# A change to a kernel

A Trainium2 kernel in raw Bass. Each change is traced through the code before it is run; then its result is given, and at the end why.

## The inputs

From the reference program:

~~~python
D_MODEL = 1024
BATCH = 1
SEQ = 512
DEPTH = 1
DEC_BATCH = 8
DEC_SEQ = 1
PAST_LEN = 2048
PAGE_SIZE = 128
HEAD_DIM = 64
MIX_WIDTH = D_MODEL
SGU_GROUPS = (MIX_WIDTH // 2) // HEAD_DIM
ATT_HEADS = (MIX_WIDTH // 2) // HEAD_DIM
SGU_WIDTH = SGU_GROUPS * HEAD_DIM
ATT_WIDTH = ATT_HEADS * HEAD_DIM
PROJ_COLS = 2 * SGU_WIDTH + 3 * ATT_WIDTH
CHUNK = 128
BLOCK = 128
DILATED_PATTERNS = ((128, 1), (512, 4), (2048, 16))
MAX_WINDOW = 2048
ROPE_THETA = 10000.0
N_EXPERT_GROUPS = 4
EXPERTS_PER_GROUP = 8
N_EXPERTS = N_EXPERT_GROUPS * EXPERTS_PER_GROUP
EXPERT_TOP_K = 2
D_EXPERT = 128
EPS = 1e-6
kernel_name = "hybrid_sgu_dilated_attn_hmoe_step"
_drawn_inputs = setup_inputs
def setup_inputs(seed: int = 0) -> dict:
    key = jax.random.key(seed)
    ks = jax.random.split(key, 20)
    f32 = jnp.float32
    nrm = lambda k, shape, scale: jax.random.normal(k, shape, f32) * scale
    buf = min(MAX_WINDOW, PAST_LEN)
    return {
        "x_prompt": nrm(ks[0], (BATCH, SEQ, D_MODEL), 1.0),
        "x_sample": nrm(ks[1], (DEC_BATCH, DEC_SEQ, D_MODEL), 1.0),
        "cache_win_k": nrm(ks[2], (DEPTH, DEC_BATCH, buf, ATT_HEADS, HEAD_DIM), 1.0),
        "cache_win_v": nrm(ks[3], (DEPTH, DEC_BATCH, buf, ATT_HEADS, HEAD_DIM), 1.0),
        "ln1_g": 1.0 + nrm(ks[4], (DEPTH, D_MODEL), 0.02),
        "w_in": nrm(ks[5], (DEPTH, D_MODEL, PROJ_COLS), D_MODEL ** -0.5),
        "sgu_norm_g": 1.0 + nrm(ks[6], (DEPTH, SGU_GROUPS, HEAD_DIM), 0.02),
        "sgu_w": nrm(ks[7], (DEPTH, SGU_GROUPS, CHUNK, CHUNK), CHUNK ** -0.5),
        "sgu_b": 1.0 + nrm(ks[8], (DEPTH, SGU_GROUPS, CHUNK), 0.02),
        "w_out": nrm(ks[9], (DEPTH, MIX_WIDTH, D_MODEL), MIX_WIDTH ** -0.5),
        "ln2_g": 1.0 + nrm(ks[10], (DEPTH, D_MODEL), 0.02),
        "w_router_group": nrm(ks[11], (DEPTH, D_MODEL, N_EXPERT_GROUPS), D_MODEL ** -0.5),
        "b_router_group": nrm(ks[12], (DEPTH, N_EXPERT_GROUPS), 0.01),
        "w_router_expert": nrm(ks[13], (DEPTH, D_MODEL, N_EXPERTS), D_MODEL ** -0.5),
        "b_router_expert": nrm(ks[14], (DEPTH, N_EXPERTS), 0.01),
        "w_gate": nrm(ks[15], (DEPTH, N_EXPERTS, D_MODEL, D_EXPERT), D_MODEL ** -0.5),
        "w_up": nrm(ks[16], (DEPTH, N_EXPERTS, D_MODEL, D_EXPERT), D_MODEL ** -0.5),
        "w_down": nrm(ks[17], (DEPTH, N_EXPERTS, D_EXPERT, D_MODEL), D_EXPERT ** -0.5),
        "lnf_g": 1.0 + nrm(ks[18], (D_MODEL,), 0.02),
    }
def setup_inputs(seed=0):
    import zlib
    import numpy as np
    out = dict(_drawn_inputs(seed))
    spreads = {}
    factors = {'sgu_norm_g': 2.786, 'ln2_g': 2.704, 'b_router_expert': 5.683, 'lnf_g': 2.908}
    for name, (base, spread) in spreads.items():
        noise = np.random.default_rng([zlib.crc32(name.encode()), seed]).standard_normal(out[name].shape)
        drawn = base * np.exp(spread * noise) if base else spread * noise
        out[name] = __import__('jax').numpy.asarray(drawn.astype(out[name].dtype))
    for name, factor in factors.items():
        out[name] = (out[name] * factor).astype(out[name].dtype)
    return out
~~~

## The kernel

This version passes the check below. Parts that the changes do not touch are left out, as marked.

~~~python
from contextlib import ExitStack
import numpy as np
import concourse.bass as bass
from concourse import mybir
F32 = mybir.dt.float32
I32 = mybir.dt.int32
F16 = mybir.dt.float16
ALU = mybir.AluOpType
ACT = mybir.ActivationFunctionType
AX = mybir.AxisListType.X
P = 128
D = 1024
KD = D // P
SEQ = 512
NS = 8
NT = SEQ // P + 1
HEADS, HD = 8, 64
W = HEADS * HD
PAST = 2048
DILATIONS = (1, 4, 16)
NPAT = len(DILATIONS)
NG, EPG = 4, 8
NE = NG * EPG
# ... lines 24 to 27 left out
TOTAL = ROUNDS * PAIRS
ROWS = SEQ + NS
EPS = 1e-6
SCALE = HD ** -0.5
# ... lines 32 to 37 stand in the diff
C_MASK = C_IDENT + P
C_ROPE = C_MASK + 4 * P
C_LTRI = C_ROPE + 2 * NT * HD
C_IOTA = C_LTRI + P
C_M100 = C_IOTA + TOTAL
C_ECODE = C_M100 + EPG
C_VAL = C_ECODE + NE
C_HM = C_VAL + 4 * NT
C_BIND = C_HM + HEADS
C_BINDT = C_BIND + NS
# ... lines 48 to 51 left out
def constants():
# ... lines 53 to 63 left out
    for t in range(NT):
        pos = (t * P + r if t < NT - 1 else np.full(P, PAST)).astype(np.float32)
        ang = (pos[:, None] * inv[None, :]).astype(np.float32).astype(np.float64)
        at = C_ROPE + t * HD
        c[:, at:at + HD] = np.concatenate([np.cos(ang), np.cos(ang)], 1) * UNDO
        at += NT * HD
        c[:, at:at + HD] = np.concatenate([-np.sin(ang), np.sin(ang)], 1) * UNDO
# ... lines 71 to 73 left out
    c[:, C_ECODE:C_ECODE + NE] = 1024 * np.arange(NE)
    for k in range(2):
        for t in range(NT):
            at = C_VAL + 2 * (k * NT + t)
# ... lines 78 to 85 stand in the diff
TILES = range(NT)
UNITS = [(_kind, t) for _kind in ("q", "k", "va", "v", "u") for t in TILES]
UNITS += [("mix", j) for j in range(4)]
OUT_ORDER = [(0, 0), (1, 0), (0, 1), (1, 1)] + [(t, h) for t in range(2, NT) for h in range(2)]
UNITS += [("out", 2 * t + h) for t, h in OUT_ORDER]
UNIT = {u: n for n, u in enumerate(UNITS)}
BY_SCALAR = ("va", "v", "u")
GROUP_AT = {"u": 0, "va": W, "q": 2 * W, "k": 3 * W, "v": 4 * W}
W_ORDER = ["q", "k", "va", "v", "u"]
# ... lines 95 to 99 left out
TURNS += [("att", 0), ("att", 1), ("att", 2), ("sgu", 0), ("sgu", 1), ("att", 3), ("sgu", 2), ("sgu", 3), ("sgu", 4)]
TURNS += [("h2", 2 * t + c) for t in range(NT) for c in range(2)]
TURN_BANK = [n % 2 for n in range(TURNS.index(("att", 0)))] + [1] * 6
TURN_BANK += [n % 2 for n in range(len(TURNS) - len(TURN_BANK))]
TURN = {u: n for n, u in enumerate(TURNS)}
SPLIT = ("h", "att", "sgu")
def turned_out(n):
    split = TURNS[n][0] in SPLIT
    return split, sum((u[0] in SPLIT) == split for u in TURNS[:n + 1])
LAST_ORDER = [NT - 1] + list(range(NT - 1))
TASKS = [(i, h) for i in range(4) for h in range(HEADS)]
FILL = []
for _kind, _t in [("v", 1), ("v", 2), ("v", 3), ("v", 4), ("pv", 0), ("pv", 1), ("u", 0), ("pv", 2), ("u", 1), ("pv", 3),
                  ("u", 2), ("u", 3), ("u", 4), ("pv", 4), ("mix", 0), ("mix", 1), ("pv", 5), ("mix", 2), ("mix", 3),
                  ("pv", 6), ("pv", 7)]:
    FILL += [(_kind, _t, part) for part in range({"pv": NPAT, "mix": 1}.get(_kind, KD))]
def fill_of(n):
    return FILL[len(FILL) * n // len(TASKS):len(FILL) * (n + 1) // len(TASKS)]
# ... lines 118 to 123 stand in the diff
          y_prompt, y_sample, k_prompt, v_prompt, k_sample, v_sample, sgu_v_sample):
    h2_dram = nc.dram_tensor("h2_rows", (ROWS, D), F32, kind="Internal").ap()
    q_dram = nc.dram_tensor("sample_q", (NS, W), F32, kind="Internal").ap()
    y2_dram = nc.dram_tensor("expert_rows", (2 * ROWS, D), F32, kind="Internal").ap()
    with ExitStack() as ctx:
# ... lines 129 to 133 left out
        hflat = sb("tokens_split", [P, KD * (SEQ + NS)])
        wflat = sb("weights_split", [P, 2 * KD * W])
        att = sb("att", [P, 4096])
        vring = sb("vring", [P, 3072])
        h2T = sb("h2T", [P, KD, P])
        gain = sb("gain", [P, D])
        gv = sb("gv", [P, 512])
        big = sb("big", [P, 4 * 6144])
# ... lines 142 to 145 left out
        small = sb("small", [P, EPG + NE + 4 * NT + HEADS + NS + NS * HEADS + 1])
        sT = sb("sT", [P, NPAT, NS * HEADS])
        wr = sb("wr", [P, KD, NG + NE])
# ... lines 149 to 154 left out
        def cut(base, at, *shape):
            n = int(np.prod(shape))
            v = base[:, at:at + n]
            if len(shape) == 2:
                return v.rearrange("p (a b) -> p a b", a=shape[0])
            if len(shape) == 3:
                return v.rearrange("p (a b c) -> p a b c", a=shape[0], b=shape[1])
            return v
        m100 = small[:, 0:EPG]
        ecode = small[:, EPG:EPG + NE]
# ... lines 165 to 171 stand in the diff
        kT = cut(big, 2048, 4, SEQ)
        mask = cut(big, 4096, 512)
        qn = cut(big, 4608, 2, W)
        qs = cut(big, 5632, W)
        kn = cut(big, 6144, NT, W)
# ... lines 177 to 186 stand in the diff
        vv = cut(big, 18432, NT, W)
        uu = cut(big, 20992, NT, W)
        cos = cut(big, 23552, NT, HD)
        sin = cut(big, 23552 + NT * HD, NT, HD)
        bcol = cut(big, 24192, HEADS)
        w00 = cut(big, 24200, HEADS)[0:NS]
        b0 = cut(big, 24208, HEADS)[0:NS]
        ew = big[:, :].rearrange("p (s m e n) -> p s m e n", s=4, m=3, e=2)
        hT = hflat[:, :].bitcast(F16).rearrange("p (a k n) -> p a k n", a=2, k=KD)
        wg = wflat[:, :].bitcast(F16).rearrange("p (s a k n) -> p s a k n", s=2, a=2, k=KD)
        pieces_a = [cut(vring, 1024 * i, 2, W) for i in range(3)] + [cut(h2T[:, :, :].rearrange("p k n -> p (k n)"), 0, 2, W)]
        pieces_b = [cut(big, 4608 + 1024 * i, 2, W) for i in range(PIECES)]
# ... lines 199 to 202 left out
        yrow = cut(wflat, 6144, 2, D)
        xg = cut(hflat, 0, 2, D)
        xsplit = hflat[:, 2048:4096].bitcast(F16).rearrange("p (b k a c) -> p b k a c", b=2, k=KD, a=2)
        sg = cut(vring, 2048, 2, 2 * CAP)
        hid = cut(vring, 2304, 2, 2 * CAP)
        idxg = vring[:, 2560:2562].bitcast(I32)
        idxs = vring[:, 2562:2564].bitcast(I32)
        s_sb = cut(att, 0, 2, 512)
        p_sb = cut(att, 1024, 2, 512)
        pt_sb = cut(att, 2048, 2, 512)
        qb = cut(att, 3072, 2, 512)
        rtmp = cut(att, 0, W)
        vr = cut(vring, 0, 2, NPAT, W)
        h2n = cut(vring, 0, 2, D)
        wt = h2T
        gvb = gv[:, 0:W]
        sall = gv[0:NS * HEADS, 0:NPAT * P + 1]
        at = [0]
        def route(*shape):
            n = int(np.prod(shape))
            v = cut(att, at[0], *shape)
            at[0] += n
            return v
        onehot_p = route(NT * P).bitcast(F16).rearrange("p (a b) -> p a b", a=2 * NT)
# ... lines 227 to 247 left out
        assert at[0] <= 3072
        esplit = [v.bitcast(F16).rearrange("p (a k f) -> p a k f", a=2, k=KD) for v in (
            att[:, 3072:4096], h2T[:, :, :].rearrange("p k n -> p (k n)"), vring[:, 0:1024], vring[:, 1024:2048])]
        tab = table.bitcast(I32)
        val_q = [cut(vring[:, 2564:3072].bitcast(F16), 0, 2 * NT, 2, PAIRS),
                 cut(vring[:, :].bitcast(F16), 0, 2 * NT, 2, TOTAL - PAIRS)]
        banks = [ctx.enter_context(nc.psum_tensor(f"bank{i}", [P, 512], F32)) for i in range(8)]
        acc, tp, sbk, ptb, ovb = banks[0:2], banks[2:4], banks[4:6], banks[6], banks[7]
# ... lines 256 to 259 left out
        w_loaded = [[sem(f"w{n}_piece{i}_in") for i in range(PIECES)] for n in range(7)]
        kq_in = [sem(f"keys_and_q_in{i}") for i in range(2)]
        q_stored = sem("q_stored")
        v_in = [sem(f"v_in{i}") for i in range(2)]
        squares, h_ready = sem("squares"), sem("h_ready")
        tp_ready, tp_free_a, tp_free_d = sem("tp_ready"), sem("tp_free_scalar"), sem("tp_free_vector")
        turn_high, w_high, w_split, fin_high = sem("turn_high"), sem("w_high"), sem("w_split"), sem("fin_high")
        va_sum, va_root = sem("va_sum"), sem("va_root")
        acc_ready, free_d, free_a = sem("acc_ready"), sem("acc_free_vector"), sem("acc_free_scalar")
        q_ready, k_ready = sem("q_ready"), sem("k_ready")
        s_ready, masked_s, exp_done, p_turned, pt_copied, pv_done, o_done = [
# ... lines 271 to 279 stand in the diff
        dv, dv_more = sem("vector_step"), sem("vector_step_more_rounds")
        gexp_in, gexp, eexp_in, eexp = sem("gexp_in"), sem("gexp"), sem("eexp_in"), sem("eexp")
        picks, ranks, onehots, tabs, tab_ready, flag_ready, cnt_ready = [
            sem(n) for n in ("picks", "ranks", "onehots", "tabs", "tab_ready", "flag_ready", "cnt_ready")]
# ... lines 284 to 299 left out
        gate_v = [w[0].rearrange("e (p k) f -> p e (k f)", k=KD) for w in (w_gate, w_up)]
# ... lines 301 to 307 left out
        def left(eng, unit):
            scalar, count = evacuated(UNIT[unit])
            eng.wait_ge(free_a if scalar else free_d, count)
# ... lines 311 to 320 left out
        def _(sp):
            sp.dma_start(x[:, 0, :], xp[0]).then_inc(x_in[0], 16)
            sp.dma_start(x[:, 1, :], xp[1]).then_inc(x_in[1], 16)
            def load_w(n):
# ... lines 325 to 328 left out
                elif n >= 1:
                    sp.wait_ge(w_split, PIECES * n)
                if n < 5:
                    at = GROUP_AT[W_ORDER[n]]
                    src = w_in_v[:, :, at:at + W]
                else:
                    src = w_out_v[:, :, (n - 5) * W:(n - 4) * W]
                for i, dst in enumerate(pieces(n)):
                    sp.dma_start(dst, src[:, 2 * i:2 * i + 2, :]).then_inc(w_loaded[n][i], 16)
            def load_k(b):
                if b >= 2:
                    sp.wait_ge(prods, b - 1)
                for p_, dil in enumerate(DILATIONS):
                    src = cache_k[0, b, PAST - P * dil:PAST:dil].rearrange("j h d -> j (h d)")
                    sp.dma_start(kring[:, b % 2, p_, :], src).then_inc(kq_in[b % 2], 16)
            def load_q(b):
# ... lines 345 to 351 stand in the diff
            load_w(0)
            for t in range(2, NT - 1):
                sp.dma_start(x[:, t, :], xp[t]).then_inc(x_in[t], 16)
# ... lines 355 to 364 left out
            sp.dma_start(small[:, :], const[:, C_M100:C_END]).then_inc(consts_in, 16)
# ... lines 366 to 382 left out
            sp.wait_ge(w_split, 4 * PIECES)
# ... lines 384 to 392 left out
            sp.wait_ge(masked_s, len(TASKS))
            sp.wait_ge(s_ready, len(TASKS))
            sp.wait_ge(self_s, 1)
            sp.wait_ge(prods, NS)
            sp.wait_ge(w_split, 7 * PIECES)
            gate_up_loads(sp, 0, 0)
            down_load(sp, 0, 0)
            sp.wait_ge(sums, NS)
            sp.wait_ge(acc_ready, UNIT[("mix", 3)] + 1)
            sp.wait_ge(sgu_s_ready, 1)
            sp.wait_ge(tp_ready, TURN[("sgu", NT - 1)] + 1)
            sp.wait_ge(out_k, 32)
            sp.wait_ge(out_s, 16)
            sp.wait_ge(fin_ready, 1)
# ... lines 407 to 433 left out
            rows = big[:, 0:2 * NT * D].rearrange("p (t k n) -> p t k n", t=NT, k=2)
            for t in LAST_ORDER:
                n = rows_of(t)
                for k in range(2):
                    at = k * ROWS + t * P
                    sp.dma_start(rows[0:n, t, k], y2_dram[at:at + n, :]).then_inc(rows_in[t], 16)
            for i, t in enumerate(LAST_ORDER):
# ... lines 441 to 444 left out
        def _(pool):
# ... lines 446 to 449 left out
            for b in range(NS):
# ... lines 451 to 455 left out
                if b >= 1:
                    pool.wait_ge(sums, b)
                nc.gpsimd.tensor_tensor(
# ... lines 459 to 465 stand in the diff
            pool.wait_ge(va_ready, NT)
            pool.dma_start(sgu_v_sample.rearrange("a b t h d -> (a b t) (h d)"), vn[0:NS, 4, :]).then_inc(out_s, 16)
            left(pool, ("v", NT - 1))
            pool.dma_start(vp, vv[:, 0:4, :]).then_inc(out_v, 16)
            pool.dma_start(v_sample.rearrange("a b t h d -> (a b t) (h d)"), vv[0:NS, 4, :]).then_inc(out_v, 16)
# ... lines 471 to 479 left out
            def gather(n, b, first=False):
                if not first:
# ... lines 482 to 496 left out
            def work(first, last):
                gather(first, 0, first == 0)
                gather(first + 1, 1, first == 0)
                gather(first + 2, 0)
                with pool.Fori(first, last - 7, 4) as i:
# ... lines 502 to 504 left out
                for n in range(last - 4, last):
                    if n + 3 < last:
                        gather(n + 3, (n + 1) % 2)
                    scatter(n, n % 2)
                for b in range(2):
                    pool.wait_ge(y_landed[b], 8 * last)
# ... lines 511 to 520 left out
        def _(act):
            act.dma_start(gain[:, :], ln1_g.partition_broadcast(P)).then_inc(gain_in, 16)
            act.dma_start(ident[:, :], const[:, C_IDENT:C_IDENT + P]).then_inc(ident_in, 16)
            def turn(unit, dst):
# ... lines 525 to 527 left out
                src = tp[TURN_BANK[n]][:, 0:4 * m].rearrange("p (c m) -> p c m", c=4)
                nc.scalar.activation(dst, src, ACT.Copy).then_inc(tp_free_a, 1)
            def turn_split(unit, dst):
# ... lines 531 to 533 left out
                src = tp[TURN_BANK[n]][:, 0:4 * m].rearrange("p (c m) -> p c m", c=4)
                nc.scalar.activation(dst, src, ACT.Copy, scale=H_UP).then_inc(turn_high, 1)
            def split_high(n, i):
                act.wait_ge(w_loaded[n][i], 16)
                if n >= 2 and i == 0:
                    act.wait_ge(acc_ready, UNIT[(W_ORDER[n - 2], NT - 1)] + 1)
                nc.scalar.activation(wg[:, n % 2, 0, 2 * i:2 * i + 2, :], pieces(n)[i], ACT.Copy,
                                     scale=W_UP).then_inc(w_high, 1)
            def cols(t):
                return slice(t * P, t * P + rows_of(t))
# ... lines 544 to 547 left out
            def square(t):
# ... lines 549 to 552 left out
                nc.scalar.activation(hbuf[0:n, t % 2, :], x[0:n, t, :], ACT.Square, scale=D ** -0.5,
                                     accum_out=stat[0:n, t:t + 1]).then_inc(squares, 1)
                root(squares, t + 1, stat[0:n, t:t + 1])
            def turn_h(t):
                for c in range(2):
                    turn_split(("h", 2 * t + c), hT[:, 0, 4 * c:4 * c + 4, cols(t)])
# ... lines 559 to 566 stand in the diff
            turn_h(2)
            square(4)
            turn_h(3)
            turn_h(4)
            for i in range(PIECES):
                split_high(1, i)
            for t in range(NT - 1):
                turn(("q", t), qT[:, :, cols(t)])
            def copy_unit(unit, dst):
                n = UNIT[unit]
                act.wait_ge(acc_ready, n + 1)
                nc.scalar.activation(dst, acc[n % 2][0:dst.shape[0], 0:W], ACT.Copy, scale=UNDO).then_inc(free_a, 1)
            for t in range(NT - 1):
                turn(("k", t), kT[:, :, cols(t)])
                split_high(2, t)
            def va(t):
# ... lines 583 to 586 left out
                z = acc[n % 2][0:rows, 0:W]
                nc.scalar.activation(vn[0:rows, t], z, ACT.Copy, scale=UNDO)
                nc.scalar.activation(sqt[0:rows], z, ACT.Square, scale=UNDO * HD ** -0.5).then_inc(free_a, 1)
# ... lines 590 to 592 left out
            for t in range(NT):
                va(t)
                if t < PIECES:
                    split_high(3, t)
            def exps(n):
                width = P * (TASKS[n][0] + 1)
# ... lines 599 to 601 left out
                nc.scalar.activation(p_sb[:, n % 2, 0:width], s_sb[:, n % 2, 0:width], ACT.Exp, scale=-1.0,
                                     bias=negm[:, n:n + 1], accum_out=den[:, n:n + 1]).then_inc(exp_done, 1)
            def copy_pt(n):
                width = P * (TASKS[n][0] + 1)
                act.wait_ge(p_turned, n + 1)
# ... lines 607 to 612 stand in the diff
                turn_split((kind, t), hT[:, 0, chunks, cols(t)])
            exps(0)
            copy_unit(("v", 0), vv[:, 0, :])
            for n in range(len(TASKS)):
                copy_pt(n)
                if n + 1 < len(TASKS):
                    exps(n + 1)
                for kind, t in finished_in(n):
                    if kind != "mix":
# ... lines 622 to 627 stand in the diff
                    act.wait_ge(sall_ready, 1)
                    nc.scalar.activation(sall, sall, ACT.Exp, bias=stat[0:64, 11:12],
                                         accum_out=stat[0:64, 12:13]).then_inc(sexp, 1)
            turn_head("att", NT - 2)
            for t in range(2, NT):
# ... lines 633 to 639 stand in the diff
                n = rows_of(t)
                left(act, ("out", 2 * t + 1))
                act.wait_ge(sample_pv, NS)
                if t >= 2:
                    act.wait_ge(h2w[t - 2], 16)
                    act.wait_ge(tp_ready, TURN[("h2", 2 * (t - 2) + 1)] + 1)
                nc.scalar.activation(h2n[0:n, t % 2, :], x[0:n, t, :], ACT.Square, scale=D ** -0.5,
                                     accum_out=stat[0:n, 16 + t:17 + t]).then_inc(sq2, 1)
                root(sq2, t + 1, stat[0:n, 16 + t:17 + t])
            def turn_h2(t):
                if t >= 1:
                    act.wait_ge(r_done, t)
                else:
                    act.wait_ge(acc_ready, UNIT[("mix", 3)] + 1)
# ... lines 654 to 662 left out
            def high_e(n, slot, q):
                act.wait_ge(gu_in[q // 2][slot], weights(n, slot))
                if not isinstance(n, int) or n > 0:
                    act.wait_ge(gu_parts, n * 4 + (q - 3))
                nc.scalar.activation(esplit[q][:, 0], places[slot][:, q // 2, q % 2, :].rearrange("p (k f) -> p k f", k=KD),
                                     ACT.Copy, scale=W_UP).then_inc(e_high, 1)
# ... lines 669 to 678 left out
            def high_x(n, b):
                act.wait_ge(turned, n + 1)
                for c in range(2):
                    last = nc.scalar.activation(xsplit[:, b, 4 * c:4 * c + 4, 0, :], sbk[c][:, :].rearrange("p (k c) -> p k c", k=4),
                                                ACT.Copy, scale=H_UP)
                last.then_inc(x_high, 1)
            def silu(n, b):
                act.wait_ge(gu_parts, n * 4 + 2)
                nc.scalar.activation(sg[:, b], ptb[:, 0:2 * CAP], ACT.Silu, scale=UNDO).then_inc(silu_done, 1)
            def copy_y(n, b, first=False):
                act.wait_ge(down_done, n + 1)
                if not first:
                    act.wait_ge(y_landed[b], scattered(n, b))
                for half in range(2):
                    last = nc.scalar.activation(yrow[:, b, half * 512:(half + 1) * 512], (acc, tp)[b][half][:, :], ACT.Copy)
                last.then_inc(y_copied, 1)
            def middle(n, b, slot, first=False):
# ... lines 696 to 723 left out
            for i, t in enumerate(LAST_ORDER):
                n = rows_of(t)
                act.wait_ge(mixed, i + 1)
                nc.scalar.activation(hflat[0:n, 0:D], x[0:n, t, :], ACT.Square, scale=D ** -0.5,
# ... lines 728 to 730 left out
        def _(dve):
            steps = {dv: 0, dv_more: 0}
            def step(ins, chain=dv):
                steps[chain] += 1
                ins.then_inc(chain, 1)
                dve.wait_ge(chain, steps[chain])
            V = nc.vector
            def low(unit, dst):
# ... lines 739 to 741 left out
                src = tp[TURN_BANK[n]][:, 0:4 * m].rearrange("p (c m) -> p c m", c=4)
                V.scalar_tensor_tensor(out=dst[:, 1], in0=src, scalar=H_UP, in1=dst[:, 0],
                                       op0=ALU.mult, op1=ALU.subtract).then_inc(tp_free_d, 1)
            def cols(t):
                return slice(t * P, t * P + rows_of(t))
            def low_h(t):
                for c in range(2):
                    low(("h", 2 * t + c), hT[:, :, 4 * c:4 * c + 4, cols(t)])
            def split_low(n, i):
                dve.wait_ge(w_high, PIECES * n + i + 1)
                V.scalar_tensor_tensor(out=wg[:, n % 2, 1, 2 * i:2 * i + 2, :], in0=pieces(n)[i], scalar=W_UP,
                                       in1=wg[:, n % 2, 0, 2 * i:2 * i + 2, :],
                                       op0=ALU.mult, op1=ALU.subtract).then_inc(w_split, 1)
# ... lines 755 to 761 left out
            def rope(kind, t):
# ... lines 763 to 765 left out
                z = acc[u % 2][0:n, 0:W].rearrange("p (h n) -> p h n", h=HEADS)
# ... lines 767 to 780 left out
            def sum_prod(b):
                dve.wait_ge(prods, b + 1)
                V.tensor_reduce(sT[:, :, b * HEADS:(b + 1) * HEADS],
                                prod[:, :, :].rearrange("p a (h n) -> p a h n", h=HEADS), AX, ALU.add).then_inc(sums, 1)
# ... lines 785 to 792 stand in the diff
            dve.wait_ge(rope_in, 32)
            rope("q", 0)
            low_h(2)
            norm(4)
# ... lines 797 to 800 left out
            for i in range(PIECES):
                split_low(1, i)
            rope("q", 3)
            rope("q", 4)
            for t in range(NT):
                rope("k", t)
                if t < PIECES:
                    split_low(2, t)
# ... lines 809 to 813 left out
            def add_mask(n):
                i, h = TASKS[n]
# ... lines 816 to 819 left out
                V.tensor_tensor_reduce(out=s_sb[:, n % 2, 0:width], in0=sbk[n % 2][:, 0:width],
                                       in1=mask[:, (3 - i) * P:4 * P], scale=-SCALE, scalar=3.0e38,
                                       op0=ALU.add, op1=ALU.min, accum_out=negm[:, n:n + 1]).then_inc(masked_s, 1)
            def scale_o(n):
                i, h = TASKS[n]
# ... lines 825 to 827 left out
                V.tensor_scalar(attn[:, i, h * HD:(h + 1) * HD], ovb[:, 0:HD], den[:, n:n + 1], None,
                                ALU.mult).then_inc(o_done, 1)
            def va(t):
# ... lines 831 to 834 left out
                left(dve, ("va", t))
# ... lines 836 to 845 left out
            for t in range(NT):
                va(t)
                if t < PIECES:
                    split_low(3, t)
                if t in (0, 1, 3):
                    sum_prod(3 + t - t // 3)
            def g8(v):
                return v.unsqueeze(2).to_broadcast([v.shape[0], HEADS, HD])
            def h8(v):
                return v.rearrange("p (h n) -> p h n", h=HEADS)
            R = NS * HEADS
            def sample_scores():
                dve.wait_ge(st_ready, 1)
                dve.wait_ge(va_ready, NT)
                step(V.tensor_scalar(sall[:, 0:NPAT * P], tp[0][0:R, 0:NPAT * P], SCALE, None, ALU.mult))
                step(V.tensor_tensor_reduce(out=stat[0:R, 40:48], in0=tp[0][0:R, 384:392], in1=hm, scale=SCALE,
                                            scalar=0.0, op0=ALU.mult, op1=ALU.add, accum_out=stat[0:R, 10:11]))
                step(V.tensor_scalar(sall[:, NPAT * P:], stat[0:R, 10:11], float(np.log(NPAT)), None, ALU.add))
                step(V.tensor_reduce(stat[0:R, 13:14], sall, AX, ALU.max))
                V.tensor_scalar(stat[0:R, 11:12], stat[0:R, 13:14], -1.0, None, ALU.mult).then_inc(sall_ready, 1)
            def sample_probs():
                dve.wait_ge(sexp, 1)
                step(V.reciprocal(stat[0:R, 14:15], stat[0:R, 12:13]))
                step(V.tensor_scalar(sall, sall, stat[0:R, 14:15], None, ALU.mult))
                dve.wait_ge(prods, NS)
                V.tensor_scalar(diag, ident[0:R, 0:R], sall[:, NPAT * P:], None, ALU.mult).then_inc(sp_ready, 1)
# ... lines 872 to 882 stand in the diff
                for g in range(2):
                    cols_ = slice((2 * j + g) * HD, (2 * j + g + 1) * HD)
                    src = acc[u % 2][:, g * 256:(g + 1) * 256].rearrange("p (t n) -> p t n", t=4)
                    last = V.scalar_tensor_tensor(out=uu[:, 0:4, cols_], in0=src,
                                                  scalar=bcol[:, 2 * j + g:2 * j + g + 1], in1=uu[:, 0:4, cols_],
                                                  op0=ALU.add, op1=ALU.mult)
                last.then_inc(free_d, 1)
            def low_head(kind, t):
                chunks = slice(4, 8) if kind == "att" else slice(0, 4)
                low((kind, t), hT[:, :, chunks, cols(t)])
            us, vs_ = uu[0:NS, 4], vn[0:NS, 4]
            tmp8 = sqt[0:NS]
            for n in range(len(TASKS)):
                if n + 2 < len(TASKS):
                    add_mask(n + 2)
                for kind, t in finished_in(n):
                    if kind == "mix":
                        if t == 0:
                            left(dve, ("u", NT - 2))
                        mix(t)
# ... lines 903 to 908 stand in the diff
                    sum_prod(NS - 2 + n // 2)
                if n == 5:
                    dve.wait_ge(consts_in, 128)
# ... lines 912 to 915 left out
                    sample_columns()
                if n == 10:
                    step(V.tensor_tensor(h8(tmp8), h8(vs_), g8(w00[:, :]), ALU.mult))
                    step(V.tensor_tensor(h8(tmp8), h8(tmp8), g8(b0[:, :]), ALU.add))
# ... lines 920 to 932 stand in the diff
                dve.wait_ge(acc_ready, u + 1)
                xh = x[0:n, t, half * 512:(half + 1) * 512]
                V.scalar_tensor_tensor(out=xh, in0=acc[u % 2][0:n, :], scalar=UNDO, in1=xh,
# ... lines 936 to 938 left out
            for t in range(NT):
# ... lines 940 to 943 left out
                left(dve, ("out", 2 * t + 1))
# ... lines 945 to 948 left out
                V.scalar_tensor_tensor(
                    out=h2n[0:n, t % 2, :].rearrange("p (k q) -> p k q", k=KD),
                    in0=x[0:n, t, :].rearrange("p (q k) -> p k q", k=KD), scalar=stat[0:n, 16 + t:17 + t],
                    in1=gain[0:n, :].rearrange("p (q k) -> p k q", k=KD),
# ... lines 953 to 957 left out
            dve.wait_ge(pv_done, len(TASKS))
# ... lines 959 to 965 left out
            V.tensor_tensor(ge, L4, over_t(gmax, NG), ALU.subtract).then_inc(gexp_in, 1)
# ... lines 967 to 975 left out
            for k, s_ in enumerate((sel, sel2)):
# ... lines 977 to 984 left out
            V.tensor_tensor(ex, m12[:, 1, :], m12[:, 0, :], ALU.subtract).then_inc(eexp_in, 1)
# ... lines 986 to 1017 left out
            def tables(part, a, b, bank, chain):
# ... lines 1019 to 1027 left out
                dve.wait_ge(tabs, part + 1)
                src = bank[:, 0:2 * m].rearrange("p (v n) -> p v n", v=2)
# ... lines 1030 to 1032 left out
                V.scalar_tensor_tensor(out=dst, in0=src, scalar=-1.0, in1=tt, op0=ALU.add, op1=ALU.add).then_inc(tab_ready, 1)
# ... lines 1034 to 1037 left out
            def low_e(n, slot, q):
                dve.wait_ge(e_high, n * 4 + (q + 1))
                V.scalar_tensor_tensor(out=esplit[q][:, 1], in0=places[slot][:, q // 2, q % 2, :].rearrange("p (k f) -> p k f", k=KD),
                                       scalar=W_UP, in1=esplit[q][:, 0], op0=ALU.mult, op1=ALU.subtract).then_inc(e_split, 1)
            def low_x(n, b):
                dve.wait_ge(x_high, n + 1)
                for c in range(2):
                    last = V.scalar_tensor_tensor(out=xsplit[:, b, 4 * c:4 * c + 4, 1, :],
                                                  in0=sbk[c][:, :].rearrange("p (k c) -> p k c", k=4), scalar=H_UP,
                                                  in1=xsplit[:, b, 4 * c:4 * c + 4, 0, :], op0=ALU.mult, op1=ALU.subtract)
                last.then_inc(x_split, 1)
# ... lines 1049 to 1102 left out
        def _(pe):
            T = nc.tensor
# ... lines 1105 to 1121 left out
            def project(unit):
# ... lines 1123 to 1125 left out
                for k in range(KD):
                    if k % 2 == 0:
                        pe.wait_ge(w_split, PIECES * W_ORDER.index(kind) + k // 2 + 1)
# ... lines 1129 to 1134 left out
            def part_of(unit, k):
                kind, t = unit
                u, n = UNIT[unit], rows_of(t)
                ins = three_passes(acc[u % 2][0:n, 0:W], slice(t * P, t * P + n), k, W_ORDER.index(kind) % 2, slice(0, W))
                if k == KD - 1:
# ... lines 1140 to 1156 left out
            def scores(n):
                i, h = TASKS[n]
# ... lines 1159 to 1162 left out
                r = slice(64 * (h % 2), 64 * (h % 2) + 64)
                T.matmul(sbk[n % 2][:, 0:P * (i + 1)], qT[r, h // 2, i * P:(i + 1) * P],
                         kT[r, h // 2, 0:P * (i + 1)], start=True, stop=True).then_inc(s_ready, 1)
            def turn_p(n):
# ... lines 1167 to 1169 left out
                for j in range(TASKS[n][0] + 1):
                    ins = T.transpose(ptb[:, j * P:(j + 1) * P], p_sb[:, n % 2, j * P:(j + 1) * P], ident[:, :])
                ins.then_inc(p_turned, 1)
            def pv(n):
                i, h = TASKS[n]
                pe.wait_ge(pt_copied, n + 1)
                if h == 0:
                    left(pe, ("v", i))
                if n >= 1:
                    pe.wait_ge(o_done, n)
                for j in range(i + 1):
                    ins = T.matmul(ovb[:, 0:HD], pt_sb[:, n % 2, j * P:(j + 1) * P],
                                   vv[:, j, h * HD:(h + 1) * HD], start=j == 0, stop=j == i)
                ins.then_inc(pv_done, 1)
            R = NS * HEADS
            def turn_scores():
                pe.wait_ge(sums, NS)
                pe.wait_ge(self_s, 1)
                pe.wait_ge(consts_in, 128)
                for p_ in range(NPAT):
                    T.transpose(tp[0][0:R, p_ * P:(p_ + 1) * P], sT[:, p_, :], ident[:, :])
                T.matmul(tp[0][0:R, 384:392], bindT, stat[0:NS, 32:40], start=True, stop=True).then_inc(st_ready, 1)
            def turn_probs():
                pe.wait_ge(sp_ready, 1)
                for p_ in range(NPAT):
                    T.transpose(tp[1][:, p_ * R:(p_ + 1) * R], sall[:, p_ * P:(p_ + 1) * P], ident[0:R, 0:R])
# ... lines 1196 to 1205 stand in the diff
                u = UNIT[("mix", j)]
                free_wait(pe, u)
                if j == 0:
                    pe.wait_ge(wt_mask, 1)
                    pe.wait_ge(va_ready, NT)
                for g in range(2):
                    ins = T.matmul(acc[u % 2][:, g * 256:(g + 1) * 256], wt[:, 2 * j + g, :],
                                   vn[:, 0:4, (2 * j + g) * HD:(2 * j + g + 1) * HD], start=True, stop=True)
                ins.then_inc(acc_ready, 1)
            def fill(kind, t, part):
                if kind == "pv":
                    sample_values(t, part)
                    return
                if kind == "mix":
                    mix(t)
                    return
                if part == 0:
                    free_wait(pe, UNIT[(kind, t)])
                    pe.wait_ge(w_split, PIECES * (W_ORDER.index(kind) + 1))
                part_of((kind, t), part)
            def turn_head(kind, t):
                if kind == "att":
                    pe.wait_ge(o_done, HEADS * (t + 1))
                else:
                    left(pe, ("mix", 3))
                turns((kind, t), quarter((attn if kind == "att" else uu)[:, t]))
# ... lines 1232 to 1236 left out
            for n in range(len(TASKS)):
                turn_p(n)
                if n + 2 < len(TASKS):
                    scores(n + 2)
                for piece in fill_of(n):
                    fill(*piece)
                pv(n)
                if n in TURN_AFTER:
                    turn_head(*TURN_AFTER[n])
                if n == 5:
                    turn_scores()
                if n == 8:
                    turn_probs()
            pe.wait_ge(o_done, len(TASKS))
            left(pe, ("v", NT - 1))
            T.matmul(tp[0][0:R, :], own, vv[0:NS, NT - 1, :], start=False, stop=True).then_inc(sample_pv, 1)
            turn_head("att", NT - 2)
            pe.wait_ge(heads_masked, 1)
# ... lines 1255 to 1261 stand in the diff
            def router(t):
                n = rows_of(t)
                wait_turned_out(pe, ("h2", 2 * t + 1))
                for k in range(KD):
                    ins = T.matmul(ptb[0:n, t * 36:(t + 1) * 36], h2T[:, k, 0:n], wr[:, k, :],
                                   start=k == 0, stop=k == KD - 1)
# ... lines 1268 to 1272 left out
            wait_turned_out(pe, ("sgu", NT - 1))
            def project_out(t, half):
# ... lines 1275 to 1277 left out
                pe.wait_ge(w_split, PIECES * (6 + half))
                if t == NT - 1:
                    pe.wait_ge(fin_copied, 1)
                for k in range(KD):
                    ins = three_passes(acc[u % 2][0:n, :], slice(t * P, t * P + n), k, (5 + half) % 2, slice(0, 512))
# ... lines 1283 to 1297 left out
            left(pe, ("out", 2 * NT - 1))
            ins = T.matmul(acc[0][:, 0:NT * NE], ltri[:, :], M[:, :, :], start=True, stop=False)
            for t in range(NT - 1):
                later = NT - 1 - t
                ins = T.matmul(acc[0][:, (t + 1) * NE:NT * NE], ones[:, :],
                               M[:, t:t + 1, :].to_broadcast([P, later, NE]), start=False, stop=t == NT - 2)
            ins.then_inc(ranks, 1)
            def table_sums(part, a, b):
                m = b - a
                pe.wait_ge(onehots, part + 1)
                for kt in range(2 * NT):
                    n = rows_of(kt % NT)
                    ins = T.matmul(tp[part][:, 0:2 * m], onehot_p[0:n, kt, :], val_q[part][0:n, kt, :, :],
                                   start=kt == 0, stop=kt == 2 * NT - 1)
                ins.then_inc(tabs, 1)
            for t in range(NT):
                ins = T.matmul(acc[1][:, 256:256 + NE], ones[:, :], M[:, t, :], start=t == 0, stop=t == NT - 1)
# ... lines 1315 to 1317 left out
            def turn_x(n, b):
                pe.wait_ge(x_landed[b], gathered(n, b))
                for k in range(KD):
# ... lines 1321 to 1383 left out
def kernel(**inputs):
# ... lines 1385 to 1407 left out
    for name, v in feeds.items():
        v = np.ascontiguousarray(v)
        arrays["in_" + name] = v
        args.append(nc.dram_tensor("in_" + name, v.shape, mybir.dt.from_np(v.dtype), kind="ExternalInput").ap())
    for name, shape in outs:
        args.append(nc.dram_tensor("out_" + name, shape, F32, kind="ExternalOutput").ap())
# ... lines 1414 to 1416 left out
~~~

## The check

Each version is built for the chip and then run in the instruction-level simulator with its race detector on. The run must end, and the outputs must be finite and agree with the reference within bounds. A version can fail by a data race, a semaphore race, a deadlock, NaN or inf, wrong values, a read of memory that it has not written, or a refusal by the build. The simulator fills memory that was never written with NaN and refuses most reads of bytes that still belong to an earlier tile.

## Change 1, to the kernel above

~~~diff
--- before.py
+++ after.py
@@ -32,6 +32,8 @@
 NEG = -1e30
 H_UP, W_UP = 16.0, 64.0
 UNDO = 1.0 / (H_UP * W_UP)
+P_UP, V_UP = 4096.0, 64.0
+UNDO_PV = 1.0 / (P_UP * V_UP)
 PIECES = 4
 FAR = 1.0e6
 C_IDENT = 0
@@ -78,8 +80,9 @@
             c[:, at] = t * P + r + 1
             c[:, at + 1] = k * ROWS + t * P + r + 1
     bh = np.arange(NS * HEADS)
-    c[bh, C_HM + bh % HEADS] = 1
-    c[bh, C_BIND + bh // HEADS] = 1
+    for part in range(2):
+        c[part * NS * HEADS + bh, C_HM + bh % HEADS] = 1
+        c[part * NS * HEADS + bh, C_BIND + bh // HEADS] = 1
     c[bh // HEADS, C_BINDT + bh] = 1
     c[:NS, C_VALID] = 1
     return c
@@ -118,6 +121,12 @@
 def finished_in(n):
     return [(kind, t) for kind, t, part in fill_of(n) if kind == "mix" or kind != "pv" and part == KD - 1]
 SPLIT_AFTER = {at + i: (group, i) for group, at in ((4, 5), (5, 13), (6, 27)) for i in range(PIECES)}
+VALUE_AFTER = {}
+for _n in range(len(TASKS)):
+    for _kind, _b, _part in fill_of(_n):
+        if (_kind, _part) == ("pv", NPAT - 1) and _b + 1 < NS:
+            VALUE_AFTER.setdefault(_n, []).append(_b + 1)
+VALUE_AFTER.setdefault(8, []).append(0)
 TURN_AFTER = {20: ("att", 0), 24: ("att", 1), 28: ("att", 2), 30: ("sgu", 0), 31: ("sgu", 1)}
 def build(nc, x_prompt, x_sample, cache_k, cache_v, ln1_g, w_in, sgu_g, sgu_wt, sgu_w, sgu_bt, sgu_b,
           w_out, ln2_g, w_router, b_router, w_gate, w_up, w_down, lnf_g, const,
@@ -165,7 +174,8 @@
         o = EPG + NE
         val = small[:, o:o + 4 * NT].rearrange("p (a v) -> p a v", v=2)
         o += 4 * NT
-        hm, bind = small[0:NS * HEADS, o:o + HEADS], small[0:NS * HEADS, o + HEADS:o + HEADS + NS]
+        hm2, bind2 = small[:, o:o + HEADS], small[:, o + HEADS:o + HEADS + NS]
+        hm, bind = hm2[0:NS * HEADS], bind2[0:NS * HEADS]
         bindT = small[0:NS, o + HEADS + NS:o + HEADS + NS + NS * HEADS]
         in_samples = small[:, o + HEADS + NS + NS * HEADS:]
         qT = cut(big, 0, 4, SEQ)
@@ -177,10 +187,11 @@
         vn = cut(big, 8704, NT, W)
         kring = cut(big, 11264, 2, NPAT, W)
         prod = cut(big, 14336, NPAT, W)
-        ptm = cut(big, 11264, NPAT, NS, NS * HEADS)
-        masked = cut(big, 12800, W)[0:NS * HEADS]
+        ptm = big[:, 11264:12800].bitcast(F16).rearrange("p (a b s r) -> p a b s r", a=NPAT, b=NS, s=2)
+        masked = cut(big, 12800, W)
         diag = cut(big, 13312, NS * HEADS)[0:NS * HEADS]
         own = cut(big, 13376, NS * HEADS)[0:NS]
+        vsplit = big[:, 13440:14976].bitcast(F16).rearrange("p (s a n) -> p s a n", s=2, a=NPAT)
         attn = cut(big, 15872, 4, W)
         sqt = cut(big, 17920, W)
         hbuf = cut(big, 15872, 2, D)
@@ -271,9 +282,9 @@
             sem(n) for n in ("s_ready", "masked_s", "exp_done", "p_turned", "pt_copied", "pv_done", "o_done")]
         ones_set, eps_set, rooted = sem("ones_set"), sem("eps_set"), sem("rooted")
         prods, sums = sem("prods"), sem("sums")
-        self_s, st_ready, sall_ready, sexp, sp_ready, stb_ready, ptm_zeroed, ptm_ready, sample_pv, heads_masked, fin_ready, fin_copied = [
+        self_s, st_ready, sall_ready, sexp, sp_ready, stb_ready, ptm_zeroed, ptm_ready, sample_pv, heads_masked, fin_ready, fin_copied, v_high, v_split = [
             sem(n) for n in ("self_s", "st_ready", "sall_ready", "sexp", "sp_ready", "stb_ready", "ptm_zeroed", "ptm_ready",
-                             "sample_pv", "heads_masked", "fin_ready", "fin_copied")]
+                             "sample_pv", "heads_masked", "fin_ready", "fin_copied", "v_high", "v_split")]
         va_ready, sgu_s_ready = sem("va_ready"), sem("sgu_s_ready")
         sq2, h2_ready, r_done = sem("sq2"), sem("h2_ready"), sem("router_done")
         h2w = [sem(f"h2_written{t}") for t in range(NT)]
@@ -345,7 +356,7 @@
                 sp.dma_start(qb[:, b % 2, :], q_dram[b].partition_broadcast(P)).then_inc(kq_in[b % 2], 16)
             def load_v(b):
                 if b >= 2:
-                    sp.wait_ge(sample_pv, b - 1)
+                    sp.wait_ge(v_split, b - 1)
                 for p_, dil in enumerate(DILATIONS):
                     src = cache_v[0, b, PAST - P * dil:PAST:dil].rearrange("j h d -> j (h d)")
                     sp.dma_start(vr[:, b % 2, p_, :], src).then_inc(v_in[b % 2], 16)
@@ -459,7 +470,7 @@
                     prod[:, :, :], kring[:, b % 2],
                     qb[:, b % 2, :].unsqueeze(1).to_broadcast([P, NPAT, W]), ALU.mult).then_inc(prods, 1)
             pool.wait_ge(prods, NS)
-            nc.gpsimd.memset(ptm[:, :, :, :], 0.0).then_inc(ptm_zeroed, 1)
+            nc.gpsimd.memset(big[:, 11264:12800], 0.0).then_inc(ptm_zeroed, 1)
             pool.wait_ge(wt_in, 16)
             nc.gpsimd.affine_select(out=wt[:, :, :], in_=wt[:, :, :], compare_op=ALU.is_ge, fill=0.0, base=0,
                                     pattern=[[0, HEADS], [1, P]], channel_multiplier=-1).then_inc(wt_mask, 1)
@@ -559,8 +570,9 @@
             square(0)
             square(1)
             turn_h(0)
+            split_high(0, 0)
             turn_h(1)
-            for i in range(PIECES):
+            for i in range(1, PIECES):
                 split_high(0, i)
             square(2)
             square(3)
@@ -607,6 +619,13 @@
                 if n >= 2:
                     act.wait_ge(pv_done, n - 1)
                 nc.scalar.activation(pt_sb[:, n % 2, 0:width], ptb[:, 0:width], ACT.Copy).then_inc(pt_copied, 1)
+            def high_v(b):
+                act.wait_ge(v_in[b % 2], 48 * (b // 2 + 1))
+                if b == 0:
+                    act.wait_ge(sums, NS)
+                if b >= 1:
+                    act.wait_ge(sample_pv, b)
+                nc.scalar.activation(vsplit[:, 0], vr[:, b % 2], ACT.Copy, scale=V_UP).then_inc(v_high, 1)
             def turn_head(kind, t):
                 act.wait_ge(acc_ready, UNIT[("u", t)] + 1)
                 chunks = slice(4, 8) if kind == "att" else slice(0, 4)
@@ -622,6 +641,8 @@
                         copy_unit((kind, t), (vv if kind == "v" else uu)[0:rows_of(t), t, :])
                 if n in SPLIT_AFTER:
                     split_high(*SPLIT_AFTER[n])
+                for b in VALUE_AFTER.get(n, []):
+                    high_v(b)
                 if n in TURN_AFTER:
                     turn_head(*TURN_AFTER[n])
                 if n == 5:
@@ -633,7 +654,7 @@
                 turn_head("sgu", t)
             act.wait_ge(fin_ready, 1)
             nc.scalar.activation(hT[:, 0, 4:8, cols(NT - 1)], ovb[:, 0:4 * NS].rearrange("p (c b) -> p c b", c=4),
-                                 ACT.Copy, scale=H_UP).then_inc(fin_high, 1)
+                                 ACT.Copy, scale=H_UP * UNDO_PV).then_inc(fin_high, 1)
             act.wait_ge(h_ready, NT)
             act.dma_start(gain[:, :], ln2_g.partition_broadcast(P)).then_inc(gain_in, 16)
             def square2(t):
@@ -785,8 +806,9 @@
             norm(0)
             norm(1)
             low_h(0)
+            split_low(0, 0)
             low_h(1)
-            for i in range(PIECES):
+            for i in range(1, PIECES):
                 split_low(0, i)
             norm(2)
             norm(3)
@@ -872,11 +894,15 @@
             def sample_columns():
                 dve.wait_ge(stb_ready, 1)
                 dve.wait_ge(ptm_zeroed, 1)
-                for b in range(NS):
-                    cols_ = slice(b * HEADS, (b + 1) * HEADS)
-                    V.tensor_copy(ptm[:, :, b, cols_],
-                                  tp[1][:, 0:NPAT * R].rearrange("p (a r) -> p a r", a=NPAT)[:, :, cols_])
-                V.tensor_copy(own, tp[1][0:NS, NPAT * R:(NPAT + 1) * R]).then_inc(ptm_ready, 1)
+                src = tp[1][:, 0:NPAT * R].rearrange("p (a r) -> p a r", a=NPAT)
+                diagonal = [(b, slice(b * HEADS, (b + 1) * HEADS)) for b in range(NS)]
+                for b, cols_ in diagonal:
+                    ins = V.tensor_scalar(ptm[:, :, b, 0, cols_], src[:, :, cols_], P_UP, None, ALU.mult)
+                step(ins)
+                for b, cols_ in diagonal:
+                    V.scalar_tensor_tensor(out=ptm[:, :, b, 1, cols_], in0=src[:, :, cols_], scalar=P_UP,
+                                           in1=ptm[:, :, b, 0, cols_], op0=ALU.mult, op1=ALU.subtract)
+                V.tensor_scalar(own, tp[1][0:NS, NPAT * R:(NPAT + 1) * R], P_UP * V_UP, None, ALU.mult).then_inc(ptm_ready, 1)
             def mix(j):
                 u = UNIT[("mix", j)]
                 dve.wait_ge(acc_ready, u + 1)
@@ -903,6 +929,10 @@
                 scale_o(n)
                 if n in SPLIT_AFTER:
                     split_low(*SPLIT_AFTER[n])
+                for b in VALUE_AFTER.get(n, []):
+                    dve.wait_ge(v_high, b + 1)
+                    V.scalar_tensor_tensor(out=vsplit[:, 1], in0=vr[:, b % 2], scalar=V_UP, in1=vsplit[:, 0],
+                                           op0=ALU.mult, op1=ALU.subtract).then_inc(v_split, 1)
                 if n in TURN_AFTER:
                     low_head(*TURN_AFTER[n])
                 if n in (1, 3):
@@ -920,13 +950,13 @@
             left(dve, ("u", NT - 1))
             V.tensor_tensor(us, us, tmp8, ALU.mult).then_inc(sgu_s_ready, 1)
             dve.wait_ge(sample_pv, NS + 1)
-            V.tensor_tensor(h8(masked), h8(tp[0][0:R, :]), g8(hm), ALU.mult).then_inc(heads_masked, 1)
+            V.tensor_tensor(h8(masked), h8(tp[0][:, :]), g8(hm2), ALU.mult).then_inc(heads_masked, 1)
             low_head("att", NT - 2)
             for t in range(2, NT):
                 low_head("sgu", t)
             dve.wait_ge(fin_high, 1)
             V.scalar_tensor_tensor(out=hT[:, 1, 4:8, cols(NT - 1)], in0=ovb[:, 0:4 * NS].rearrange("p (c b) -> p c b", c=4),
-                                   scalar=H_UP, in1=hT[:, 0, 4:8, cols(NT - 1)],
+                                   scalar=H_UP * UNDO_PV, in1=hT[:, 0, 4:8, cols(NT - 1)],
                                    op0=ALU.mult, op1=ALU.subtract).then_inc(fin_copied, 1)
             def add_out(t, half):
                 n, u = rows_of(t), UNIT[("out", 2 * t + half)]
@@ -1196,10 +1226,11 @@
                 T.matmul(tp[1][0:NS, NPAT * R:(NPAT + 1) * R], bind, diag, start=True, stop=True).then_inc(stb_ready, 1)
             def sample_values(b, p_):
                 if p_ == 0:
-                    pe.wait_ge(v_in[b % 2], 48 * (b // 2 + 1))
+                    pe.wait_ge(v_split, b + 1)
                     if b == 0:
                         pe.wait_ge(ptm_ready, 1)
-                ins = T.matmul(tp[0][0:R, :], ptm[:, p_, b, :], vr[:, b % 2, p_, :], start=b + p_ == 0, stop=False)
+                T.matmul(tp[0][:, :], ptm[:, p_, b, :, :], vsplit[:, 0, p_, :], start=b + p_ == 0, stop=False)
+                ins = T.matmul(tp[0][0:R, :], ptm[:, p_, b, 0, :], vsplit[:, 1, p_, :], start=False, stop=False)
                 if p_ == NPAT - 1:
                     ins.then_inc(sample_pv, 1)
             def mix(j):
@@ -1255,7 +1286,7 @@
             turn_head("sgu", 2)
             turn_head("sgu", 3)
             for c in range(4):
-                ins = T.matmul(ovb[:, c * NS:(c + 1) * NS], masked[:, c * P:(c + 1) * P], bind, start=True, stop=True)
+                ins = T.matmul(ovb[:, c * NS:(c + 1) * NS], masked[:, c * P:(c + 1) * P], bind2, start=True, stop=True)
             ins.then_inc(fin_ready, 1)
             pe.wait_ge(sgu_s_ready, 1)
             turns(("sgu", NT - 1), quarter(uu[0:NS, 4]))
~~~

### Trace

1. The diff, hunk by hunk.
- Constants: `P_UP`, `V_UP`, `UNDO_PV` are added. `C_HM` and `C_BIND` are filled on rows 0..127.
- Schedule: `VALUE_AFTER` maps an attention task n to the sample batches whose values are split after it.
- Views: `hm2`, `bind2` on 128 partitions; `ptm` as fp16 in `big[11264:12800]`; `masked` on 128 partitions; new `vsplit`, fp16 in `big[13440:14976]`.
- Semaphores `v_high`, `v_split`.
- `load_v` waits on `v_split` in place of `sample_pv`.
- The Pool memset covers the same bytes of `big` in fp32.
- Scalar: one piece of split 0 is moved between `turn_h(0)` and `turn_h(1)`; `high_v` is added and called in the task loop; the final scale is changed.
- Vector: the same move for `split_low`; `sample_columns` writes high and low parts; the low part of the values comes after `scale_o`; `masked` and the final low part change.
- Tensor: `sample_values` waits on `v_split` and issues two matmuls; the final matmul uses `bind2`.

2. Sizes. `ptm` has 3*8*2*64 = 3072 fp16 = 1536 words, 11264 to 12800. `vsplit` has 2*3*512 = 3072 fp16 = 1536 words, 13440 to 14976. `masked` ends at 13312, `diag` at 13376, `own` at 13440. These do not overlap each other. `vsplit` lies over the second half of `kring` and over `prod` (14336 on).

3. Can `vsplit` be written while Pool or Vector still uses `kring` or `prod`? `high_v(0)` has `act.wait_ge(sums, NS)`. Each `sums` increment follows `dve.wait_ge(prods, b + 1)`, so all key products and their reductions are complete. That closes it. Vector issues the last `sum_prod` at n = 3, and `high_v(0)` stands at n = 8, so this wait is met.

4. Arithmetic. The stationary operand `ptm[:, p_, b, :, :]` gives 128 columns: rows 0..63 hold high P times high V, rows 64..127 low P times high V. The second matmul adds high P times low V into rows 0..63. `hm2` masks both halves and `bind2` sums them. `own` carries `P_UP * V_UP`, and both final evacuations apply `H_UP * UNDO_PV`. P at most 1 gives 4096, and 64 times unit-normal values stays in the hundreds, so fp16 does not overflow. The subtraction signs yield x - high, which is right.

5. Vector read after write in `sample_columns`: the low part reads the high part of `ptm`. The Trainium skill says in its VectorE page that the DRAIN does not make a same-engine read-after-write safe; `step(ins)` supplies a semaphore wait after the last of the eight writes, and that engine's queue is strict FIFO. Closed.

6. Written bits of `tp[0]`: the first matmul (b = 0, p_ = 0) has start on all 128 partitions, so all four quadrants are cleared and then set. The following `start=False` matmuls accumulate correctly. Rows 64..127 never receive `stop=True`; the Trainium skill's PSUM page states that `last_mm` has no observable effect. No wrong sum follows from it.

7. Reuse of `vr`: `load_v(b)` for b = 2 waits `v_split >= 1`, meaning batch 0's high read (Scalar, before `v_high`) and low read (Vector) are both finished. Middle, b = 5: `v_split >= 4`, batch 3 finished. Correct. Reuse of `vsplit`: `high_v(b)` waits `sample_pv >= b`, so Tensor has read batch b-1.

8. The moved `split_high(0, 0)`: `w_high` still rises in piece order 0,1,2,3, and `split_low(0, 0)` waits for 1. Both engines carry the same interleaving: `turn_h(0)`, piece 0, `turn_h(1)` against `low_h(0)`, piece 0, `low_h(1)`. No cycle is visible.

9. Schedule by hand. `FILL` lengths: v1..v4 take 0-31; pv0 32-34; pv1 35-37; u0 38-45; pv2 46-48; u1 49-56; pv3 57-59; u2, u3, u4 60-83; pv4 84-86; mix0, mix1 87-88; pv5 89-91; mix2, mix3 92-93; pv6 94-96; pv7 97-99. Total 100 over 32 tasks. `fill_of(8)` is [25, 28), `fill_of(10)` is [31, 34), `fill_of(11)` is [34, 37), `fill_of(12)` is [37, 40), `fill_of(15)` is [46, 50), `fill_of(31)` is [96, 100).
The last part of pv0 is piece 34, in n = 11, so `VALUE_AFTER[11] = [1]`. Likewise pv1 ends in 12, giving batch 2; pv2 in 15, batch 3; pv3 in 19, batch 4; pv4 in 27, batch 5; pv5 in 29, batch 6; pv6 in 31, batch 7. Batch 0 is at n = 8.

10. Batch 0: split after n = 8, first used by piece 32 in `fill_of(10)`. Tensor reaches n = 10 after `pv(8)`, so Vector can pass `scale_o(8)` and increment `v_split` to 1. This trip is fine.

11. Can batch 1 be split before it is needed? Tensor at n = 11 issues `turn_p(11)`, `scores(13)`, then the fill: piece 34 is (pv, 0, 2), raising `sample_pv` to 1; piece 35 is (pv, 1, 0), which executes `pe.wait_ge(v_split, b + 1)` with value 2. Only afterwards comes `pv(11)`, which raises `pv_done` to 12.

12. Who raises `v_split` to 2? Scalar at n = 11: `copy_pt(11)` needs `p_turned` 12, already issued; `exps(12)` needs the mask of task 12, issued by Vector at n = 10; `high_v(1)` needs `sample_pv >= 1`, which piece 34 supplies. So `v_high` reaches 2. Vector at n = 11: `add_mask(13)` has its scores; then `scale_o(11)`; and only after it `dve.wait_ge(v_high, b + 1)` and the instruction with `.then_inc(v_split, 1)`. `scale_o(11)` multiplies `ovb` by `den[:, 11:12]`, the result of `pv(11)`. Its wait lines are left out, but the read of `ovb` for task 11 has to follow `pv_done` 12, and Tensor's own `pe.wait_ge(o_done, n)` shows the single buffer alternating this way.

13. The cycle: Tensor waits at piece 35 for `v_split` 2; Vector's second `v_split` increment sits behind `scale_o(11)`; `scale_o(11)` waits for `pv(11)`; `pv(11)` sits behind piece 35 in Tensor's program. No other instruction increments `v_split`. The Trainium skill's TensorE page limits reordering to pulling LDWEIGHTS ahead, with matmuls in program order, so `pv(11)` cannot pass.

14. Remaining trips. Batch 2: split after 12, needed at piece 46 in n = 15, fine. Batch 3 at 15, needed at 57 in n = 18, fine. Batches 4, 5 and 6 have a gap of at least one task: 19 to 27, 27 to 28, 29 to 30. Batch 7: split after 31, needed at piece 97, also in n = 31 before `pv(31)`, the same cycle again.

15. Weighing. Layout, scaling, PSUM bits and buffer reuse all hold. The cycle at n = 11 is independent of timing and comes before any later concern. The run is forecast to stop with Tensor waiting on `v_split` and Vector on `pv_done`.

Verdict before the run: it deadlocks (chance of passing: 4 in 100).

### Result

The version deadlocked.

~~~text
DeadlockException: Deadlock detected!
simulate(): machine quiescent with 15 timeline(s) still parked — deadlock:
  Core 0: DVE waits for PE, PE waits for DVE.
  The program has branches, so an instruction said to be still to come may never run.
  Core 0: DVE is stuck at I-2210 (TensorScalarPtr, kernel.py:850): pv_done (Sem167) is 11 and must be >= 12. PE I-3863 (Matmult, kernel.py:1211) would add 1, but comes 6 instructions after I-3856, where PE is stuck; 20 more instructions would add to it.
  Core 0: PE is stuck at I-3856 (Matmult, kernel.py:1232): v_split (Sem187) is 1 and must be >= 2. DVE I-2212 (TensorScalarPtr, kernel.py:934) would add 1, but comes 1 instruction after I-2210, where DVE is stuck; 6 more instructions would add to it.
  Core 0: SP is stuck at I-154 (DMACopy, kernel.py:362): v_split (Sem187) is 1 and must be >= 2. DVE I-2212 (TensorScalarPtr, kernel.py:934) would add 1, but 
~~~

## Trying a fix

Steps 12 to 14 found this fault: DVE at I-2210 wants pv_done 12 from I-3863, PE at I-3856 wants v_split 2 from I-2212. Values must be split before scale_o(n); that also breaks batch 7's cycle at n = 31. The message's SP entry is cut.

~~~diff
--- before.py
+++ after.py
@@ -927,11 +927,11 @@
                             left(dve, ("u", NT - 2))
                         mix(t)
-                scale_o(n)
-                if n in SPLIT_AFTER:
-                    split_low(*SPLIT_AFTER[n])
                 for b in VALUE_AFTER.get(n, []):
                     dve.wait_ge(v_high, b + 1)
                     V.scalar_tensor_tensor(out=vsplit[:, 1], in0=vr[:, b % 2], scalar=V_UP, in1=vsplit[:, 0],
                                            op0=ALU.mult, op1=ALU.subtract).then_inc(v_split, 1)
+                scale_o(n)
+                if n in SPLIT_AFTER:
+                    split_low(*SPLIT_AFTER[n])
                 if n in TURN_AFTER:
                     low_head(*TURN_AFTER[n])
~~~

At n = 11 and n = 31 Scalar's copy_pt, exps and high_v need only work that Tensor issues before the blocked piece, so v_split can rise before pv(n). Other batches gain no wait on pv(n). Buffer guards stay the same. Left are the hidden order of SP's loads, since high_v(3) now wants its values at n = 15, and the numerics of the split, which no run has reached. Passing is more likely than not. Chance of passing: 72 in 100.

The patched version stopped with an error in the simulator.

~~~text
RuntimeError: Attempt to read from psum tensor bank2 but that data is in the middle of an accumulation group. 
~~~

### A second try, on top of the first

The first fault is gone: the message names no wait, but a read of bank2, which is tp[0], inside an open accumulation group. Change 1 lets sample_values write tp[0][:, :] on 128 rows with stop=False, while the one stop=True stands in the matmul of own into tp[0][0:R, :], rows 0 to 63. Rows 64 to 127 stay open, and masked now reads all 128. Step 6 weighed only the chip, where the flag does nothing. This repair is to close every row read. A stop on the last 128-row product would put matmuls with start=False after the close, so the last matmul is widened instead. own gets both halves of the columns, each times P_UP * V_UP / 2, and bind2 adds them. It then ends at 13504, so vsplit moves there. Other printed groups stop on their rows.

~~~diff
--- before.py
+++ after.py
@@ -191,6 +191,6 @@
         masked = cut(big, 12800, W)
         diag = cut(big, 13312, NS * HEADS)[0:NS * HEADS]
-        own = cut(big, 13376, NS * HEADS)[0:NS]
-        vsplit = big[:, 13440:14976].bitcast(F16).rearrange("p (s a n) -> p s a n", s=2, a=NPAT)
+        own = cut(big, 13376, 2 * NS * HEADS)[0:NS]
+        vsplit = big[:, 13504:15040].bitcast(F16).rearrange("p (s a n) -> p s a n", s=2, a=NPAT)
         attn = cut(big, 15872, 4, W)
         sqt = cut(big, 17920, W)
@@ -903,5 +903,8 @@
                     V.scalar_tensor_tensor(out=ptm[:, :, b, 1, cols_], in0=src[:, :, cols_], scalar=P_UP,
                                            in1=ptm[:, :, b, 0, cols_], op0=ALU.mult, op1=ALU.subtract)
-                V.tensor_scalar(own, tp[1][0:NS, NPAT * R:(NPAT + 1) * R], P_UP * V_UP, None, ALU.mult).then_inc(ptm_ready, 1)
+                for s in range(2):
+                    last = V.tensor_scalar(own[:, s * R:(s + 1) * R], tp[1][0:NS, NPAT * R:(NPAT + 1) * R],
+                                           P_UP * V_UP / 2, None, ALU.mult)
+                last.then_inc(ptm_ready, 1)
             def mix(j):
                 u = UNIT[("mix", j)]
@@ -1281,5 +1284,5 @@
             pe.wait_ge(o_done, len(TASKS))
             left(pe, ("v", NT - 1))
-            T.matmul(tp[0][0:R, :], own, vv[0:NS, NT - 1, :], start=False, stop=True).then_inc(sample_pv, 1)
+            T.matmul(tp[0][:, :], own, vv[0:NS, NT - 1, :], start=False, stop=True).then_inc(sample_pv, 1)
             turn_head("att", NT - 2)
             pe.wait_ge(heads_masked, 1)
~~~

The last matmul now stops all 128 rows before sample_pv reaches NS + 1, on which masked waits. Halving is exact, and hm2 and bind2 treat both halves alike. Space: own takes 13376 to 13504, vsplit 13504 to 15040, below attn at 15872; the waits on sums and ptm_zeroed still cover the old key bytes. What remains is a later fault, in values or in left-out lines, that the stop hid. That is the smaller risk. Chance of passing: 82 in 100.

The patched version passed the check.

The pass bears out both patches in the simulator; the patched version was not run on a chip. The first removes the deadlock: the split no longer stands behind `scale_o(n)`. The second closes all 128 rows, which the simulator asks; on a chip the flag changes no sum. "Values must be split before scale_o(n)" is too strict as said of every batch: only batches 1 and 7 are needed in the task that splits them. "need only work that Tensor issues" omits Vector's `masked_s` and the loads counted by `v_in`. Given up: 64 words and a second Vector write for `own`.

## Why change 1 failed

A wait must not precede, on its engine, the work that its increment needs. The rule comes from the code: semaphores are raised by instructions that each engine issues in program order. A chip would hang too, since the Trainium skill's TensorE page keeps matmuls in program order. Before the change `sample_values` waited on `v_in`, which DMAs raise, so nothing tied it to `scale_o(n)` of its own task.

The deadlock hid a second fault. In the simulator, in this kernel, a read of PSUM needs the accumulation group of that data closed on every row that it reads. Before the change the products, the closing matmul and the reader `masked` all had rows 0 to 63. The change widened the products and the reader and left the closing matmul as it was. On a chip the flag alone would change no sum: the Trainium skill's PSUM page gives `last_mm` no observable effect. The refusal was the simulator's.

The trace in hindsight. The forecast of a deadlock was right, by the right cause. Steps 11 to 13 decided it and hold, with the schedule of step 9: 100 pieces, and `fill_of(11)` is [34, 37). Step 12 rested on the left-out wait inside `scale_o`; the message confirms it. The first message shows `v_split` at 1, so step 10's batch 0 did get through. Step 14's second cycle, batch 7 within task 31, was never reached in the failing version, and the patched version has the split before `scale_o(31)`.

Step 6 saw that rows 64 to 127 never receive `stop=True` and was right that no wrong sum follows. It did not ask whether the check would refuse the read, and step 15 counted the PSUM side as holding. The second message names only bank2, not the rows; closing those rows removed the error. The pass supports the layout, scaling and buffer reuse of steps 2 to 7 in the simulator only, with `own` widened and `vsplit` moved.

To carry over. When a wait on another engine's work is added to an interleaved schedule, compute for each item the task that produces it and the task that needs it. Check whether the producer stands behind a result the waiting engine issues later, first of all where both are the same task. When an accumulation is widened to more rows, check that its closing matmul covers every row that is read.
